# A change to a kernel

A Trainium2 kernel in raw Bass. Each change is traced through the code before it is run; then its result is given, and at the end why.

## The inputs

From the reference program:

~~~python
D_MODEL = 1024
BATCH = 1
SEQ = 512
DEPTH = 2
CHUNK = 64
N_MIXERS = 2
HEAD_SIZE = 64
N_HEADS = D_MODEL // HEAD_SIZE
D_FF = 4 * D_MODEL
CONV_WIDTH = 3
D_DECAY_LORA = 64
D_AAA_LORA = 64
D_MV_LORA = 32
D_GATE_LORA = 160
N_CONV_LAYERS = (DEPTH + 1) // 2
N_RWKV_LAYERS = DEPTH // 2
N_VRES = max(N_RWKV_LAYERS - 1, 0)
N_MOD = 6
NORM_EPS = 1e-6
GN_EPS = 64e-5
N_A_LAYERS = DEPTH // 2
N_B_LAYERS = DEPTH - N_A_LAYERS
GDN_HEADS = 8
GDN_DK = 128
GDN_DV = 128
GDN_KDIM = GDN_HEADS * GDN_DK
GDN_VDIM = GDN_HEADS * GDN_DV
QKV_DIM = 2 * GDN_KDIM + GDN_VDIM
GDN_PROJ_DIM = QKV_DIM + GDN_VDIM + 2 * GDN_HEADS
CONV_WIDTH_2 = 4
SB_HEADS = 8
SB_DH = D_MODEL // SB_HEADS
SB_DIM = SB_HEADS * SB_DH
Q_BLOCK = 128
D_FF_2 = -(-8 * D_MODEL // (3 * 256)) * 256
EPS = 1e-6
_drawn_inputs = setup_inputs
def setup_inputs(seed=0):
    out = dict(first_inputs(seed))
    for name, value in second_inputs(seed + 1).items():
        if name != "x":
            out[name + "_2"] = value
    return out
def setup_inputs(seed=0):
    import zlib
    import numpy as np
    out = dict(_drawn_inputs(seed))
    spreads = {}
    factors = {'rw_w1': 8.0,
     'rw_w2': 8.0,
     'rw_a0': 7.363,
     'rw_a1': 7.137,
     'rw_a2': 7.176,
     'rw_k_k': 2.97,
     'rw_ln_w': 7.011,
     'rw_ln_b': 8.0,
     'attn_norm_2': 5.245,
     'ffn_norm_2': 5.213,
     'gdn_o_gain_2': 8.0,
     'kv_norm_2': 24.507,
     'k_gain_2': 24.186,
     'sb_q_gain_2': 23.656}
    for name, (base, spread) in spreads.items():
        noise = np.random.default_rng([zlib.crc32(name.encode()), seed]).standard_normal(out[name].shape)
        drawn = base * np.exp(spread * noise) if base else spread * noise
        out[name] = __import__('jax').numpy.asarray(drawn.astype(out[name].dtype))
    for name, factor in factors.items():
        out[name] = (out[name] * factor).astype(out[name].dtype)
    return out
~~~

## The kernel

This version passes the check below. Parts that the changes do not touch are left out, as marked.

~~~python
from contextlib import ExitStack
import numpy as np
import concourse.bass as bass
from concourse import mybir
from concourse.alu_op_type import AluOpType as ALU
F32 = mybir.dt.float32
F32R = mybir.dt.float32r
ACT = mybir.ActivationFunctionType
SCRATCH = 4096
P = 128
T = 512
KT = 8
D = 1024
COLS = {}
def _cols():
    at = 0
# ... lines 17 to 20 left out
        COLS[name] = (at, n)
        at += n
    return at
NCOL = _cols()
# ... lines 25 to 32 left out
        parts.append(np.ascontiguousarray(np.broadcast_to(a, (P, a.shape[1])), dtype=np.float32))
# ... lines 34 to 91 left out
    def up(self, *step):
        self.n += 1
        if not self.final and step in self.value:
            raise ValueError(f"{self.handle.name} {step} counted twice")
        if self.final and self.value.get(step) != self.n:
            raise ValueError(f"{self.handle.name} {step} counted otherwise")
        self.value[step] = self.n
        return self.handle, 1
    def at(self, *step):
        return self.handle, (self.value[step] if self.final else 1)
# ... lines 102 to 105 left out
    def use(self, key, tally, *step, hold=False):
        while self.n % len(self.tiles) in self.held:
            self.n += 1
        i = self.n % len(self.tiles)
        self.n += 1
        if hold:
            self.held.add(i)
        if key in self.turn:
            raise ValueError(f"{key} planned twice")
        self.turn[key] = (i, self.last[i], tally)
        self.last[i] = (tally, step)
    def let_go(self, key):
        self.held.discard(self.turn[key][0])
    def tile(self, key):
        return self.tiles[self.turn[key][0]]
    def free(self, key):
        _, last, tally = self.turn[key]
        return last[0].at(*last[1]) if last else (tally.handle, 0)
class Nothing:
    def then_inc(self, sem, n):
        return self
# ... lines 127 to 133 left out
    def wait_ge(self, sem, value):
        pass
# ... lines 136 to 138 left out
    def wait_ge(self, sem, value):
        if self.reached.get(sem.name, 0) < value:
            self.reached[sem.name] = value
            self.e.wait_ge(sem, value)
# ... lines 143 to 161 left out
def build(nc, x, cols, crow, tab, w, lo2, out):
    ctx = ExitStack()
    with ctx:
        at = [SCRATCH + 128]
# ... lines 166 to 171 left out
        X = place("X", [P, KT, T], F32)
        hh_at = at[0]
        HH = place("HH", [P, KT, T], F32R)
        HL = place("HL", [P, KT, T], F32R)
# ... lines 176 to 183 left out
        CC = place("CC", [P, NCOL], F32)
        TB = place("TB", [P, NMAIN], F32)
        MOD = place("MOD", [P, 96], F32)
        ADA = place("ADA", [P, 4, 512], F32)
        EX = place("EX", [P, 512], F32)
        RST = place("RST", [P, T], F32)
        ACC = place("ACC", [P, T], F32)
        TMP = place("TMP", [P, 2, T], F32)
        SM = place("SM", [P, 64], F32)
        row_at = at[0]
        CROW = place("CROW", [P, D], F32)
# ... lines 195 to 200 stand in the diff
            a, n = COLS[name]
            assert i < n
            return CC[:, a + i:a + i + 1]
        EPS = {1e-6: 0, 64e-5: 1, 1e-12: 2}
        def eps_col(v):
            a, _ = TAB["eps"]
            return TB[:, a + EPS[v]:a + EPS[v] + 1]
# ... lines 208 to 210 left out
        def modcol(layer, which, k):
            a = 48 * layer + 8 * which + k
            return MOD[:, a:a + 1]
        PS = [ctx.enter_context(nc.psum_tensor(f"ps{i}", [P, 512], F32)) for i in range(8)]
        def semaphore(name):
            return ctx.enter_context(nc.semaphore(name))
        s_cols, s_row, s_tab = semaphore("s_cols"), semaphore("s_row"), semaphore("s_tab")
        s_x = [semaphore(f"s_x{i}") for i in range(4)]
        s_st = [semaphore(f"s_st{i}") for i in range(3)]
        s_ad = [semaphore(f"s_ad{i}") for i in range(8)]
# ... lines 221 to 225 left out
        mm, norm_mm = tally("dense_summed"), tally("norm_summed")
        scan_mm, gdn_mm, att_mm = tally("scan_summed"), tally("gdn_summed"), tally("att_summed")
        hi, half, out_act = tally("weight_high"), tally("input_high"), tally("out_activated")
        norm_act, square = tally("norm_activated"), tally("squared")
        scan_act, gdn_act, att_act = tally("scan_activated"), tally("gdn_activated"), tally("att_activated")
        lo, ada = tally("weight_low"), tally("modulation_summed")
        norm_vec, out_vec, res = tally("norm_vector"), tally("out_vector"), tally("residual_added")
        scan_vec, gdn_vec, att_vec = tally("scan_vector"), tally("gdn_vector"), tally("att_vector")
        took, scaled = tally("input_read"), tally("weight_scaled")
        sumsq, scan_pool, gdn_pool = tally("squares_added"), tally("scan_pool"), tally("gdn_pool")
        att_pool = tally("att_pool")
        sched = order()
        chunk = [pos for pos, (name, _) in enumerate(sched) if name != "ada"]
# ... lines 239 to 243 left out
        J = {"conv_in": runs("cin", 0, 12), "conv_out": runs("cout", 0, 4), "r": runs("rkv", 0, 4),
# ... lines 245 to 276 left out
        big, sml, tmp = Ring(PS[0:4]), Ring(PS[4:8]), Ring([TMP[:, 0, :], TMP[:, 1, :]])
# ... lines 278 to 280 left out
        def sync_load(e, pos):
            name, i = sched[pos]
            _, kt, c = STREAM[name]
            if pos >= 3:
                before, b = sched[pos - 3]
                if before == "ada":
                    e.wait_ge(*ada.at(2 * b + 1))
                else:
                    e.wait_ge(*lo.at(number[before, b]))
# ... lines 290 to 298 left out
        def vector_low(e, j, part=0, parts=1):
            pos = chunk[j]
            _, kt, c = shape(j)
            n = kt * c
            cut = slice(n * part // parts, n * (part + 1) // parts)
            e.wait_ge(*hi.at(j))
            o = e.tensor_tensor(WL[:, j % 3, cut], ST[:, pos % 3, cut], WH[:, j % 3, cut].bitcast(F32),
                                ALU.subtract)
            if part == parts - 1:
                o.then_inc(*lo.up(j))
        def scalar_take(e, key):
            for pos in take[key]:
                if sched[pos][0] != "ada":
                    scalar_high(e, number[sched[pos]])
        def vector_take(e, key):
            for pos in take[key]:
                name, i = sched[pos]
                if name == "ada":
                    vector_sums(e, pos, i)
                else:
                    if name == "lwa":
                        vector_scale(e, pos)
                    vector_low(e, number[sched[pos]])
        def vector_scale(e, pos):
            tile = ST[:, pos % 3, :].rearrange("p (k c) -> p k c", k=KT)
            e.wait_ge(*landed(pos))
            e.wait_ge(s_cols, 16)
            for c, n, tag in ((P, 1, "W"), (P + 64, 4, "A")):
                a = COLS["mu"][0] + 8 * n
                part = tile[:, :, c:c + 64]
                e.tensor_tensor(part, part, CC[:, a:a + 8][:, :, None].broadcast_to((P, KT, 64)),
                                ALU.mult).then_inc(*scaled.up(tag))
            e.wait_ge(*scaled.at("A"))
            e.tensor_tensor(tile[:, :, 0:P], tile[:, :, 0:P], tile[:, :, P:2 * P],
                            ALU.subtract).then_inc(*scaled.up("rest"))
        def halves(j):
            _, kt, c = shape(j)
# ... lines 336 to 342 stand in the diff
                                   scale=1.0, scalar=col("ada_b", f), op0=ALU.mult, op1=ALU.add,
                                   accum_out=MOD[:, f:f + 1]).then_inc(*ada.up(f))
        def vector_sums(e, pos, n):
# ... lines 346 to 352 stand in the diff
            e.wait_ge(s_cols, 16)
            e.wait_ge(*ada.at(a + 7))
            e.scalar_tensor_tensor(out=SM[:, s:s + 8], in0=MOD[:, a:a + 8], scalar=1.0, in1=CC[:, g:g + 8],
                                   op0=ALU.add, op1=ALU.mult).then_inc(*norm_vec.up(tag, "gain"))
        def plan_squares(tag):
            for k in range(1, KT):
                plan_square(tag, k)
        def plan_square(tag, k):
            if k == KT - 1 and tag != "final":
                tmp.use(("square", tag, k), norm_mm, tag)
# ... lines 363 to 366 left out
        def sums_of(tag):
            return EX if tag == "attn0" else ACC
        def scalar_square(e, tag, k):
            for t in squares_of(tag):
                scale = 1.0
                if t == "attn0":
                    scale = SM[:, 56 + k:57 + k]
# ... lines 374 to 376 left out
                e.activation(tmp.tile(("square", t, k)) if k else sums_of(t)[:, :], X[:, k, :], ACT.Square,
                             scale=scale).then_inc(*square.up(t, k))
# ... lines 379 to 388 left out
        def scalar_both(e):
            g = CC[:, COLS["final_g"][0]:COLS["final_g"][0] + 8]
            e.wait_ge(*norm_vec.at("both", "v"))
            e.activation(SM[:, 48:56], SM[:, 56:64], ACT.Ln).then_inc(*norm_act.up("both", "ln"))
            e.wait_ge(*norm_act.at("both", "ln"))
            e.activation(SM[:, 48:56], SM[:, 48:56], ACT.Exp, scale=-0.5).then_inc(*norm_act.up("both", "exp"))
        def vector_both(e):
            a, b = COLS["final_g"][0], COLS["attn_norm"][0]
            g, v, r, t = CC[:, a:a + 8], SM[:, 56:64], SM[:, 48:56], SM[:, 16:24]
            e.wait_ge(s_cols, 16)
            e.tensor_tensor(v, g, g, ALU.mult).then_inc(*norm_vec.up("both", "g2"))
            e.wait_ge(*norm_vec.at("both", "g2"))
            e.tensor_scalar(v, v, 1e-6, None, ALU.add).then_inc(*norm_vec.up("both", "v"))
            yield
            e.wait_ge(*norm_act.at("both", "exp"))
            e.tensor_tensor(t, r, r, ALU.mult).then_inc(*norm_vec.up("both", "r2"))
            e.wait_ge(*norm_vec.at("both", "r2"))
            e.tensor_tensor(t, t, v, ALU.mult).then_inc(*norm_vec.up("both", "r"))
            e.wait_ge(*norm_vec.at("both", "r"))
            e.tensor_scalar(t, t, -0.5, 1.5, ALU.mult, ALU.add).then_inc(*norm_vec.up("both", "s"))
            e.wait_ge(*norm_vec.at("both", "s"))
            e.tensor_tensor(t, t, r, ALU.mult).then_inc(*norm_vec.up("both", "rstd"))
            e.wait_ge(*norm_vec.at("both", "rstd"))
            e.tensor_tensor(v, v, t, ALU.mult).then_inc(*norm_vec.up("both", "root"))
            e.tensor_tensor(r, g, CC[:, b:b + 8], ALU.mult).then_inc(*norm_vec.up("both", "gain"))
            yield
        def plan_rms(tag):
            sml.use(("rms", tag), norm_vec, tag, "r")
            tmp.use(("rms", tag), norm_vec, tag, "rstd")
        def tensor_rms(e, tag, sums=ACC):
# ... lines 419 to 421 left out
            e.wait_ge(*sml.free(("rms", tag)))
            o = e.matmul(sml.tile(("rms", tag))[:, :], tb("ones"), sums[:, :], start=True, stop=last)
# ... lines 424 to 427 left out
            o.then_inc(*norm_mm.up(tag))
        def scalar_rsqrt(e, into, ps, scale, eps, step, *key):
            n = into.shape[0]
            e.activation(into, ps, ACT.Ln, scale=scale, bias=eps_col(eps)[0:n]).then_inc(*step.up(*key, "ln"))
            e.wait_ge(*step.at(*key, "ln"))
            e.activation(into, into, ACT.Exp, scale=-0.5).then_inc(*step.up(*key, "exp"))
        def vector_rsqrt(e, into, also, ps, scale, eps, step, *key):
# ... lines 435 to 440 left out
            e.scalar_tensor_tensor(out=into, in0=also, scalar=1.5, in1=into, op0=ALU.add,
                                   op1=ALU.mult).then_inc(*step.up(*key, "rstd"))
        def scalar_rms(e, tag, eps=1e-6):
            e.table("natural_log_exp_and_others")
            e.wait_ge(*norm_mm.at(tag))
            scalar_rsqrt(e, RST[:, :], sml.tile(("rms", tag))[:, :], 1.0 / D, eps, norm_act, tag)
        def vector_rms(e, tag, eps=1e-6):
            e.wait_ge(*norm_act.at(tag, "exp"))
# ... lines 449 to 457 left out
        def vector_split(e, tag, gcol, bcol, of=None, ks=range(KT)):
            def low(k):
                e.wait_ge(*half.at(tag, k))
                t = tmp.tile(("split", tag, k))
                if bcol:
                    e.scalar_tensor_tensor(out=HL[:, k, :], in0=t, scalar=bcol(k), in1=HH[:, k, :].bitcast(F32),
                                           op0=ALU.add, op1=ALU.subtract).then_inc(*norm_vec.up(tag, "lo", k))
                else:
                    e.tensor_tensor(HL[:, k, :], t, HH[:, k, :].bitcast(F32),
                                    ALU.subtract).then_inc(*norm_vec.up(tag, "lo", k))
            e.wait_ge(s_cols, 16)
            e.wait_ge(*norm_vec.at(of or tag, "rstd"))
            for k in ks:
                e.wait_ge(*tmp.free(("split", tag, k)))
                e.scalar_tensor_tensor(out=tmp.tile(("split", tag, k)), in0=X[:, k, :], scalar=gcol(k),
                                       in1=RST[:, :], op0=ALU.mult,
                                       op1=ALU.mult).then_inc(*norm_vec.up(tag, "t", k))
# ... lines 475 to 479 left out
        def scalar_split(e, tag, bcol, free, of=None, ks=range(KT)):
            if free and not of:
                e.wait_ge(*mm.at(*free))
            for k in ks:
# ... lines 484 to 486 left out
                e.activation(HH[:, k, :], tmp.tile(("split", tag, k)), ACT.Identity,
                             bias=bcol(k) if bcol else 0.0).then_inc(*half.up(tag, k))
# ... lines 489 to 515 left out
        def tensor_dense(e, tag, H, L, high, low, after=None, hooked=True, begun=(0,), norm=None, first=0):
            for n, j in enumerate(J[tag]):
# ... lines 518 to 520 left out
                e.wait_ge(*lo.at(j))
# ... lines 522 to 538 left out
        def vector_residual(e, tag, gcol, layer, which, then=None):
            for m, ks in residual_turns(tag, then):
# ... lines 541 to 546 left out
                if gcol:
                    e.wait_ge(*ada.at(48 * layer + 8 * which + m))
                    e.scalar_tensor_tensor(out=X[:, m, :], in0=ps[:, :], scalar=gcol(m), in1=X[:, m, :],
                                           op0=ALU.mult, op1=ALU.add).then_inc(*res.up(tag, m))
                else:
                    e.tensor_tensor(X[:, m, :], X[:, m, :], ps[:, :], ALU.add).then_inc(*res.up(tag, m))
                for k in ks[1]:
                    vector_low_input(e, then, k)
        def vector_low_input(e, tag, k):
            e.wait_ge(*half.at(tag, k))
            e.scalar_tensor_tensor(out=HL[:, k, :], in0=X[:, k, :], scalar=UNSCALED[tag](k),
                                   in1=HH[:, k, :].bitcast(F32), op0=ALU.mult,
                                   op1=ALU.subtract).then_inc(*norm_vec.up(tag, "lo", k))
        UNSCALED = {"ffn0": lambda k: col("ffn_norm", k), "ffn1": lambda k: col("ffn_norm", 8 + k),
                    "kv": lambda k: col("kv_norm", k), "attn1": lambda k: col("attn_norm", 8 + k)}
# ... lines 562 to 575 left out
                if squares or then:
                    e.wait_ge(*res.at(tag, m))
                if squares:
                    scalar_square(e, squares, m)
                for k in ks[1]:
                    scalar_high_input(e, then, k, mm.at(*before) if before else mm.at(tag, 7))
        def scalar_high_input(e, tag, k, free):
            e.wait_ge(*free)
# ... lines 584 to 589 stand in the diff
                for m in (2 * n, 2 * n + 1):
                    if m % 6 in (0, 2):
                        big.use(("conv_in", m), out_act, "conv_in", m)
                        tmp.use(("gate", m), out_vec, "u", m + 1)
                    elif m % 6 in (1, 3):
                        big.use(("conv_in", m), out_vec, "u", m)
                    else:
                        big.use(("conv_in", m), out_vec, "y", m)
            plan_residual("conv_out", "mlp0")
        def conv_high(k):
# ... lines 600 to 616 stand in the diff
        def scalar_conv(e):
            for k in range(KT):
                e.wait_ge(s_x[k // 2], 16)
# ... lines 620 to 631 stand in the diff
            scalar_high(e, 2)
            for n, j in enumerate(J["conv_in"]):
                scalar_take(e, ("take", j))
                for m in (2 * n, 2 * n + 1):
                    k = 2 * (m // 6) + m % 2
                    if m % 6 in (0, 2):
                        e.wait_ge(*mm.at("conv_in", m))
                        e.wait_ge(*tmp.free(("gate", m)))
                        e.activation(tmp.tile(("gate", m)), big.tile(("conv_in", m))[:, :],
# ... lines 641 to 689 stand in the diff
                for m in (2 * n, 2 * n + 1):
                    ps = big.tile(("conv_in", m))
                    f = m % 2 if m % 6 > 3 else m % 6 // 2
                    k = 2 * (m // 6) + f
                    e.wait_ge(*mm.at("conv_in", m))
                    if m % 6 in (1, 3):
                        e.wait_ge(*out_act.at("conv_in", m - 1))
                        e.wait_ge(*scan_pool.at("pad"))
# ... lines 698 to 704 left out
                        e.tensor_scalar(CV[:, f, :], U[:, f, 0:T], col("conv_w", k), None,
                                        ALU.mult).then_inc(*out_vec.up("c0", m))
                        for q in (1, 2):
                            e.wait_ge(*out_vec.at(f"c{q - 1}", m))
                            e.scalar_tensor_tensor(out=CV[:, f, :], in0=U[:, f, q:q + T],
                                                   scalar=col("conv_w", 8 * q + k), in1=CV[:, f, :], op0=ALU.mult,
                                                   op1=ALU.add).then_inc(*out_vec.up(f"c{q}", m))
                    elif m % 6 in (4, 5):
                        e.wait_ge(*out_vec.at("c2", 6 * (m // 6) + 1 + 2 * f))
                        e.tensor_tensor(CV[:, f, :], CV[:, f, :], ps[:, :],
                                        ALU.mult).then_inc(*out_vec.up("y", m))
                        e.wait_ge(*out_act.at("conv_hi", k))
                        e.tensor_tensor(GL[:, k, :], CV[:, f, :], GH[:, k, :].bitcast(F32),
# ... lines 718 to 727 stand in the diff
            for f in (KT + k, k):
                e.dma_start(W0[:, f, :], w["ada"][f // 2, :, D * (f % 2):D * (f % 2) + D]).then_inc(s_ad[k], 16)
        def plan_up(tag):
            for n, j in enumerate(J[tag]):
                plan_take(j)
                for m in (2 * n, 2 * n + 1):
                    big.use((tag, m), out_act, tag, "relu", m)
# ... lines 735 to 739 left out
        def scalar_up(e, tag, before):
            for n, j in enumerate(J[tag]):
                scalar_take(e, ("take", j))
                for m in (2 * n, 2 * n + 1):
# ... lines 744 to 751 left out
                    e.activation(GH[:, m, :], t, ACT.Identity).then_inc(*out_act.up(tag, "high", m))
        def vector_up(e, tag):
            for n, j in enumerate(J[tag]):
                vector_take(e, ("take", j))
                for m in (2 * n, 2 * n + 1):
                    e.wait_ge(*out_act.at(tag, "high", m))
                    e.tensor_tensor(GL[:, m, :], tmp.tile((tag, m)), GH[:, m, :].bitcast(F32),
                                    ALU.subtract).then_inc(*out_vec.up(tag, m))
# ... lines 760 to 765 left out
        def tensor_mlp(e, a):
            tensor_rms(e, f"mlp{a}")
            for g in range(2):
                tensor_dense(e, f"up{a}{g}", HH, HL, split_high(f"mlp{a}"), split_low(f"mlp{a}"))
                tensor_dense(e, f"down{a}{g}", GH, GL, up_high(f"up{a}{g}"), up_low(f"up{a}{g}"))
        def scalar_mlp(e, a, before, then):
# ... lines 772 to 774 left out
            scalar_split(e, f"mlp{a}", lambda k: modcol(a, 3, k), before)
# ... lines 776 to 778 left out
        def vector_mlp(e, a):
# ... lines 780 to 784 left out
            vector_split(e, f"mlp{a}", lambda k: SM[:, s + k:s + k + 1], lambda k: modcol(a, 3, k))
            for g in range(2):
                vector_up(e, f"up{a}{g}")
                next(both, None)
                vector_residual(e, f"down{a}{g}", lambda m: modcol(a, 5, m), a, 5)
# ... lines 790 to 799 left out
        def scalar_gate(e, tag, before, norm):
            for n, j in enumerate(J[tag]):
# ... lines 802 to 806 left out
                e.activation(t, t, ACT.Silu).then_inc(*out_act.up(tag, "silu", n))
                e.wait_ge(*out_vec.at(tag, "value", n))
                e.wait_ge(*mm.at(*before))
                e.activation(GH[:, n, :], t, ACT.Identity).then_inc(*out_act.up(tag, "high", n))
        def vector_gate(e, tag, norm):
            for n, j in enumerate(J[tag]):
                vector_take(e, ("take", j))
                if n == 0 and norm:
                    vector_rms(e, norm)
                    e.wait_ge(*norm_vec.at(norm, "rstd"))
# ... lines 817 to 821 left out
                e.wait_ge(*out_act.at(tag, "silu", n))
                e.tensor_tensor(t, t, RST[:, :], ALU.mult).then_inc(*out_vec.up(tag, "rescaled", n))
# ... lines 824 to 828 left out
                e.tensor_tensor(GL[:, n, :], t, GH[:, n, :].bitcast(F32),
                                ALU.subtract).then_inc(*out_vec.up(tag, "low", n))
# ... lines 831 to 888 left out
        def tensor_lora(e):
# ... lines 890 to 892 left out
            e.wait_ge(*lo.at(j))
            e.wait_ge(*big.free(("lora", 0)))
            for k in range(KT):
                e.wait_ge(*half.at("h", k))
# ... lines 897 to 900 left out
                e.wait_ge(*norm_vec.at("h", "lo", k))
# ... lines 902 to 907 left out
            e.wait_ge(*lo.at(j))
            for i in (2, 3):
                e.wait_ge(*big.free(("lora", i)))
            for k in range(KT):
                e.wait_ge(*half.at("mixG", k))
# ... lines 913 to 916 left out
                e.wait_ge(*norm_vec.at("mixG", "lo", k))
# ... lines 918 to 937 left out
        def scalar_projections(e):
# ... lines 939 to 941 left out
            for k in range(KT):
                e.wait_ge(*norm_vec.at("ht", k))
                e.activation(HT[:, k, 1:T + 1], tmp.tile(("ht", k)), ACT.Identity,
                             bias=modcol(1, 0, k)).then_inc(*half.up("ht", k))
                e.wait_ge(*half.at("ht", k))
                e.wait_ge(*scan_pool.at("first"))
                e.activation(PH[:, k, :], HT[:, k, :], ACT.Identity).then_inc(*half.up("h", k))
# ... lines 949 to 968 left out
        def vector_mix(e, tag, n):
            def low(k):
                e.wait_ge(*half.at("mix" + tag, k))
                if tag == "G":
                    e.wait_ge(*read("h", ("lora", 0), min(k + 1, KT - 1)))
                e.tensor_tensor(HL[:, k, :], tmp.tile(("split", "mix" + tag, k)), HH[:, k, :].bitcast(F32),
                                ALU.subtract).then_inc(*norm_vec.up("mix" + tag, "lo", k))
            for k in range(KT):
                e.wait_ge(*scan_pool.at("diff", k))
                e.wait_ge(*tmp.free(("split", "mix" + tag, k)))
                e.scalar_tensor_tensor(out=tmp.tile(("split", "mix" + tag, k)), in0=VV[:, k, :],
                                       scalar=col("mu", 8 * n + k), in1=HT[:, k, 1:T + 1], op0=ALU.mult,
                                       op1=ALU.add).then_inc(*norm_vec.up("mix" + tag, "t", k))
# ... lines 982 to 984 left out
        def vector_projections(e):
            vector_gain(e, "rwkv", 16, 1, 1, 24)
            vector_rms(e, "rwkv")
            e.wait_ge(*norm_vec.at("rwkv", "rstd"))
            def low(k):
                e.wait_ge(*half.at("h", k))
                e.tensor_tensor(PL[:, k, :], HT[:, k, :], PH[:, k, :].bitcast(F32),
                                ALU.subtract).then_inc(*norm_vec.up("h", "lo", k))
            for k in range(KT):
                e.wait_ge(*tmp.free(("ht", k)))
                e.scalar_tensor_tensor(out=tmp.tile(("ht", k)), in0=X[:, k, :], scalar=SM[:, 24 + k:25 + k],
                                       in1=RST[:, :], op0=ALU.mult, op1=ALU.mult).then_inc(*norm_vec.up("ht", k))
# ... lines 997 to 1011 left out
        def pool_projections(e):
            e.wait_ge(*mm.at("down01", 7))
            e.memset(HT[:, :, 0:1], 0.0).then_inc(*scan_pool.up("first"))
            e.wait_ge(*scan_pool.at("first"))
            for k in range(KT):
                e.wait_ge(*half.at("ht", k))
                e.tensor_tensor(VV[:, k, :], HT[:, k, 0:T], HT[:, k, 1:T + 1],
                                ALU.subtract).then_inc(*scan_pool.up("diff", k))
# ... lines 1020 to 1159 left out
        def tensor_pre(e, m):
# ... lines 1161 to 1181 left out
            for g in range(2):
                ps = prep_b.tile(("gb", m, g))
                e.wait_ge(*scan_vec.at("a", m))
                e.wait_ge(*scan_pool.at("b", m))
# ... lines 1186 to 1209 left out
                o = e.matmul(prep_b.tile(("at", m))[rows(hh), 64 * c:64 * c + 64], RI[b][rows(hh), c, 128:192],
                             tb("idk", rows(hh)), start=True, stop=True)
# ... lines 1212 to 1243 left out
        def scalar_pre(e, m):
# ... lines 1245 to 1249 left out
            e.activation(T0, pre_b(m).tile(("w", m))[:, :], ACT.Sigmoid,
                         bias=col("w0", m)).then_inc(*scan_act.up("sg", m))
            e.wait_ge(*scan_mm.at("a", m))
            e.activation(T5, pre_b(m).tile(("a", m))[:, :], ACT.Sigmoid,
                         bias=col("a0", m)).then_inc(*scan_act.up("ao", m))
# ... lines 1255 to 1276 left out
            e.activation(RH[b][:, :, 64:128], h64(prep_b.tile(("at", m))[:, :]),
                         ACT.Copy).then_inc(*scan_act.up("at", m))
# ... lines 1279 to 1356 left out
            e.tensor_tensor(TT[b][:, :, :], BG[b][:, :, 128:192], over(tb2("up"), 8),
                            ALU.mult).then_inc(*scan_vec.up("t00", m))
# ... lines 1359 to 1813 left out
        def tensor_project(e, h):
            for n, j in enumerate(J[f"gin{h}"]):
                wh, wl = halves(j)
                for r in (2 * n, 2 * n + 1):
                    ps, c0 = pro_b.tile(("raw", h, r)), P * (r % 2)
# ... lines 1819 to 2004 left out
        def scalar_head(e, h):
            S = SETS[h % 2]
            QK, VG, SQ, SK, WT, OT = S["qk"], S["v"], S["e"], S["w"], S["w"], S["e"]
# ... lines 2008 to 2124 left out
            e.tensor_tensor(TTh[:, :, :], AL[:, :, 64:128], bc(tg2("up")), ALU.mult).then_inc(*gdn_vec.up("t00", h))
# ... lines 2126 to 2278 left out
        def vector_out(e, k):
            e.wait_ge(*half.at("o", k))
            e.tensor_tensor(HL[:, k, :], OF[:, k, :], HH[:, k, :].bitcast(F32),
                            ALU.subtract).then_inc(*norm_vec.up("o", "lo", k))
            yield
        def vector_gdn(e):
# ... lines 2285 to 2303 left out
            e.wait_ge(*norm_vec.at("final", "rstd"))
# ... lines 2305 to 2310 left out
            e.tensor_copy(GC[:, 32:64], sml.tile(("betas",))[:, 0:32]).then_inc(*gdn_vec.up("betas"))
            e.tensor_copy(GC[:, 0:32], sml.tile(("gc",))[:, 0:32])
            e.tensor_copy(GC[:, 64:128], sml.tile(("gc",))[:, 64:128]).then_inc(*gdn_vec.up("columns"))
            e.wait_ge(*gdn_vec.at("columns"))
# ... lines 2315 to 2337 left out
        SQ = place("SQ", [P, 2, T], F32, ar_at + 49152)
# ... lines 2339 to 2341 left out
        NORMED = {"kk": (KS, "k_gain"), "qq": (QS, "q_gain")}
# ... lines 2343 to 2348 left out
        RCOL = MOD[:, 0:4]
# ... lines 2350 to 2381 left out
        def tensor_norm(e, tag, m):
            e.wait_ge(*att_act.at(tag, "square", m))
            e.wait_ge(*sml.free((tag, m)))
            e.matmul(sml.tile((tag, m))[:, :], tb("ones"), SQ[:, m % 2, :], start=True,
                     stop=True).then_inc(*att_mm.up(tag, m))
        def scalar_norm(e, tag, m):
# ... lines 2388 to 2392 left out
            e.activation(into, into, ACT.Exp, scale=-0.5).then_inc(*att_act.up(tag, m, "exp"))
# ... lines 2394 to 2398 left out
        def vector_norm(e, tag, m):
            into, rstd, s = NORMED[tag][0], SQ[:, m % 2, :], tmp.tile((tag, m))
            e.wait_ge(*att_act.at(tag, m, "exp"))
            e.tensor_tensor(s, s, rstd, ALU.mult).then_inc(*att_vec.up(tag, m, "r"))
# ... lines 2403 to 2406 left out
            e.scalar_tensor_tensor(out=rstd, in0=s, scalar=1.5, in1=rstd, op0=ALU.add,
                                   op1=ALU.mult).then_inc(*att_vec.up(tag, m, "rstd"))
            e.wait_ge(*att_vec.at(tag, m, "rstd"))
            e.tensor_tensor(into[:, m, :], into[:, m, :], rstd, ALU.mult).then_inc(*att_vec.up(tag, "normed", m))
# ... lines 2411 to 2425 left out
        def vector_normed(e, tag):
            into, gain = NORMED[tag]
            for n, j in enumerate(J[tag]):
                vector_take(e, ("take", j))
                for m in (2 * n, 2 * n + 1):
# ... lines 2431 to 2437 left out
                    e.tensor_scalar(into[:, m, :], big.tile((tag, m))[:, :], col(gain), None,
                                    ALU.mult).then_inc(*att_vec.up(tag, "gain", m))
# ... lines 2440 to 2466 left out
        def scalar_attend(e):
            for t in range(len(ATTEND) + 5):
# ... lines 2469 to 2474 left out
                for h, j in unit(t):
# ... lines 2476 to 2483 left out
                    e.activation(Z, ps[:, 0:w_], ACT.Identity, scale=SCALE).then_inc(*att_act.up("z", h, j))
                    if h > 3:
                        e.wait_ge(*att_mm.at("rest", h - 4, 0))
                    e.activation(L, ps[:, 0:w_], ACT.Abs, scale=SCALE).then_inc(*att_act.up("abs", h, j))
                    e.wait_ge(*att_act.at("abs", h, j))
                    e.activation(L, L, ACT.Exp, scale=-1.0).then_inc(*att_act.up("abs exp", h, j))
                    e.wait_ge(*att_act.at("abs exp", h, j))
                    e.activation(L, L, ACT.Ln, bias=1.0).then_inc(*att_act.up("ln", h, j))
                for h, j in unit(t - 5):
                    if j == 0:
                        e.wait_ge(*att_mm.at("o", h, 0))
                        e.activation(HH[:, h, :], out_b.tile(("o", h))[:, :], ACT.Copy).then_inc(*att_act.up("high", h))
        def vector_attend(e):
            for t in range(len(ATTEND) + 6):
# ... lines 2498 to 2521 left out
                for h, j in unit(t - 6):
                    if j == 0:
                        e.wait_ge(*att_act.at("high", h))
                        e.tensor_tensor(HL[:, h, :], out_b.tile(("o", h))[:, :], HH[:, h, :].bitcast(F32),
                                        ALU.subtract).then_inc(*att_vec.up("low", h))
# ... lines 2527 to 2530 left out
        def tensor_sb(e):
            tensor_dense(e, "kk", HH, HL, split_high("kv"), split_low("kv"),
                         lambda m: tensor_norm(e, "kk", m - 1) if m else None, norm="sb")
            for n, j in enumerate(J["vv"]):
                wh, wl = halves(j)
                e.wait_ge(*lo.at(j))
                for i in range(4 * n, 4 * n + 4):
                    ps, ts = big.tile(("vv", i)), slice(P * (i % 4), P * (i % 4) + P)
                    e.wait_ge(*big.free(("vv", i)))
                    if i == 0:
                        e.wait_ge(*norm_vec.at("sb", "rstd"))
                        e.wait_ge(*sml.free(("rcol",)))
# ... lines 2543 to 2560 left out
        def scalar_sb(e):
            scalar_normed(e, "kk")
            for n, j in enumerate(J["vv"]):
                scalar_take(e, ("take", j))
                for i in range(4 * n, 4 * n + 4):
# ... lines 2566 to 2572 left out
                    e.activation(VT[:, i % 4, 256 * n:256 * n + 256], big.tile(("vv", i))[:, 0:256], ACT.Identity,
                                 scale=RCOL[:, i % 4:i % 4 + 1]).then_inc(*out_act.up("vv", i))
# ... lines 2575 to 2578 left out
            e.wait_ge(*lo.at(number["so", 1]))
            scalar_attend(e)
            scalar_residual(e, "so", "ffn1", "ffn1")
        def vector_sb(e):
            vector_normed(e, "kk")
            for n, j in enumerate(J["vv"]):
                vector_take(e, ("take", j))
                if n == 0:
                    e.wait_ge(*att_mm.at("rcol"))
                    e.tensor_copy(RCOL, sml.tile(("rcol",))[:, 0:4]).then_inc(*att_vec.up("rcol"))
# ... lines 2589 to 2628 left out
        def scalar_program(e):
            e.dma_start(X[:, 0:2, :], x[:, 0:2, :]).then_inc(s_x[0], 16)
            e.dma_start(X[:, 4:6, :], x[:, 4:6, :]).then_inc(s_x[2], 16)
# ... lines 2632 to 2657 left out
        def sync_program(e):
            e.dma_start(X[:, 2:4, :], x[:, 2:4, :]).then_inc(s_x[1], 16)
            e.dma_start(X[:, 6:8, :], x[:, 6:8, :]).then_inc(s_x[3], 16)
            e.dma_start(CROW[:, :], crow).then_inc(s_row, 16)
            e.dma_start(CC[:, :], cols).then_inc(s_cols, 16)
# ... lines 2663 to 2666 left out
            for pos in range(3, len(sched)):
                if sched[pos] == ("lwa", 0):
                    e.wait_ge(*ada.at(95))
# ... lines 2670 to 2684 left out
            for m in range(KT):
                e.wait_ge(*res.at("dn11", m))
                e.dma_start(out[:, m, :], X[:, m, :]).then_inc(s_out, 16)
# ... lines 2688 to 2708 left out
def layout(inputs):
    def vec(a):
        return np.asarray(a).reshape(-1, P).T
    def chunks(a, c=256):
        a = np.asarray(a)
        k, n = a.shape
        return np.ascontiguousarray(a.reshape(k // P, P, n // c, c).transpose(2, 1, 0, 3)).reshape(n // c, P, -1)
# ... lines 2716 to 2719 left out
    g = {k: np.asarray(v) for k, v in inputs.items()}
    cols = {
        "c": vec(g["c"]), "norm_g": vec(g["norm_g"]), "final_g": vec(g["final_g"]), "ada_b": vec(g["ada_b"]),
        "conv_w": vec(g["conv_w"]), "mu": vec(g["rw_mu"]), "w0": vec(g["rw_w0"]), "a0": vec(g["rw_a0"]),
        "k_k": vec(g["rw_k_k"]), "k_a": vec(g["rw_k_a"]), "r_k": vec(g["rw_r_k"]), "ln_w": vec(g["rw_ln_w"]),
        "ln_b": vec(g["rw_ln_b"]), "attn_norm": vec(g["attn_norm_2"]), "ffn_norm": vec(g["ffn_norm_2"]),
        "kv_norm": vec(g["kv_norm_2"]), "gconv": vec(g["gdn_conv_w_2"]), "o_gain": vec(g["gdn_o_gain_2"]),
        "k_gain": vec(g["k_gain_2"]), "q_gain": vec(g["sb_q_gain_2"]), "a_log": rowpad(g["gdn_a_log_2"][0]),
# ... lines 2728 to 2734 stand in the diff
    parts = []
    for q in range(4):
        a, b = 256 * q, 256 * q + P
        for f in (a, b):
            parts += [cin[:, 1024 + f:1024 + f + P], cin[:, 2048 + f:2048 + f + P]]
        parts.append(cin[:, a:a + 256])
    rkv = g["rw_w_rkv"][0]
# ... lines 2742 to 2752 left out
    w = {
# ... lines 2754 to 2760 left out
        "ada": ada, "gu": cat(*[gu(a) for a in g["ffn_w_gu_2"]]), "dn": cat(*[m2(a, 11) for a in g["ffn_w_down_2"]]),
# ... lines 2762 to 2764 left out
    return {
        "x": g["x"][0].T.reshape(KT, P, T).transpose(1, 0, 2), "cols": packed, "tab": tables(),
        "lo2": lo2, "crow": np.broadcast_to(g["c"].reshape(1, D), (P, D)), **{"w_" + k: v for k, v in w.items()},
    }
def kernel(**inputs):
# ... lines 2770 to 2778 left out
    return np.ascontiguousarray(y.transpose(1, 0, 2).reshape(D, T).T).reshape(1, T, D)
~~~

## The check

Each version is built for the chip and then run in the instruction-level simulator with its race detector on. The run must end, and the outputs must be finite and agree with the reference within bounds. A version can fail by a data race, a semaphore race, a deadlock, NaN or inf, wrong values, a read of memory that it has not written, or a refusal by the build. The simulator fills memory that was never written with NaN and refuses most reads of bytes that still belong to an earlier tile.

## Change 1, to the kernel above

~~~diff
--- before.py
+++ after.py
@@ -195,6 +195,7 @@
         assert at[0] <= 229368, at[0]
         W0 = place("W0", [P, 16, D], F32, ar_at)
         HX = place("HX", [P, KT, T], F32, hh_at + 16384)
+        CSIL = EX[:, 0:KT]
         U = place("U", [P, 2, T + 2], F32, ar_at + 32768 + 16384)
         CV = place("CV", [P, 2, T], F32, ar_at + 32768 + 16384 + 8192)
         def col(name, i=0):
@@ -336,7 +337,7 @@
             return (WH[:, j % 3, 0:kt * c].rearrange("p (k c) -> p k c", k=kt),
                     WL[:, j % 3, 0:kt * c].rearrange("p (k c) -> p k c", k=kt))
         def modulation(e, f, tile, before):
-            d = f // KT % 2 if f < 2 * KT else f % 2
+            d = f % 2
             if before is not None:
                 e.wait_ge(*ada.at(before))
             e.tensor_tensor_reduce(out=ADA[:, 2 * d:2 * d + 2, :], in0=tile, in1=CROW[:, :].rearrange("p (a b) -> p a b", a=2),
@@ -346,7 +347,7 @@
             tile = ST[:, pos % 3, :].rearrange("p (f a b) -> p f a b", f=2, a=2)
             e.wait_ge(*landed(pos))
             for q in range(2):
-                modulation(e, 2 * n + q, tile[:, q], 2 * n + q - 2 if n > KT else (KT - 1, 2 * KT - 1)[q])
+                modulation(e, 2 * n + q, tile[:, q], 2 * n + q - 2)
         def vector_gain(e, tag, g0, layer, which, s):
             a = 48 * layer + 8 * which
             g = COLS["norm_g"][0] + g0
@@ -584,6 +585,7 @@
             e.activation(HH[:, k, :], X[:, k, :], ACT.Identity, scale=UNSCALED[tag](k)).then_inc(*half.up(tag, k))
         def plan_conv():
             plan_rms("conv")
+            sml.use(("shift",), norm_act, "shift", KT - 1)
             plan_split("conv")
             for n, j in enumerate(J["conv_in"]):
                 plan_take(j)
@@ -600,17 +602,28 @@
             return out_act.at("conv_hi", k)
         def conv_low(k):
             return out_vec.at("conv_lo", k)
+        def tensor_shift(e, k):
+            e.wait_ge(s_ad[k], 32)
+            for q in range(KT):
+                o = e.matmul(sml.tile(("shift",))[:, k:k + 1], W0[:, k, P * q:P * q + P], CSIL[:, q:q + 1],
+                             start=(q == 0), stop=(q == KT - 1))
+            o.then_inc(*norm_mm.up("shift", k))
         def tensor_conv(e):
             e.wait_ge(s_tab, 16)
             e.wait_ge(*sml.free(("rms", "conv")))
             e.wait_ge(*norm_vec.at("conv", "sum", KT - 1))
             e.matmul(sml.tile(("rms", "conv"))[:, :], tb("ones"), ACC[:, :], start=True,
                      stop=True).then_inc(*norm_mm.up("conv"))
+            e.wait_ge(*norm_act.at("silu columns"))
+            e.wait_ge(*sml.free(("shift",)))
+            tensor_shift(e, 0)
             high, low = split_high("conv"), split_low("conv")
             for n, ks in ((0, range(3)), (1, range(3)), (0, (3,)), (1, (3,)), (0, (4,)), (1, (4,)), (0, (5,)),
                           (1, (5,)), (0, (6,)), (1, (6,)), (0, (7,)), (1, (7,))):
-                e.wait_ge(*lo.at(J["conv_in"][n]))
                 for k in ks:
+                    if n == 0 and k + 1 < KT:
+                        tensor_shift(e, k + 1)
+                    e.wait_ge(*lo.at(J["conv_in"][n]))
                     tensor_group(e, "conv_in", n, [2 * n, 2 * n + 1], k, HH, HL, high, low)
             tensor_dense(e, "conv_in", HH, HL, high, low, first=2)
             tensor_dense(e, "conv_out", GH, GL, conv_high, conv_low)
@@ -620,12 +633,22 @@
                 e.activation(HX[:, k, :] if k else ACC[:, :], X[:, k, :], ACT.Square).then_inc(*square.up("conv", k))
             e.wait_ge(s_row, 16)
             e.activation(CROW[:, :], CROW[:, :], ACT.Silu).then_inc(*norm_act.up("silu"))
+            e.wait_ge(s_cols, 16)
+            c0 = COLS["c"][0]
+            e.activation(CSIL, CC[:, c0:c0 + KT], ACT.Silu).then_inc(*norm_act.up("silu columns"))
             scalar_rms(e, "conv")
             scalar_high(e, 0)
             for k in range(KT):
-                e.wait_ge(*scan_pool.at("xr", k))
-                e.wait_ge(*norm_vec.at("conv", "gain", k))
-                e.activation(HH[:, k, :], HX[:, k, :], ACT.Identity, scale=SM[:, 8 + k:9 + k],
+                g = col("norm_g", k)
+                e.wait_ge(*ada.at(KT + k))
+                e.activation(SM[:, 8 + k:9 + k], MOD[:, 8 + k:9 + k], ACT.Identity, scale=g,
+                             bias=g).then_inc(*norm_act.up("gain", k))
+                e.wait_ge(*norm_mm.at("shift", k))
+                e.activation(MOD[:, k:k + 1], sml.tile(("shift",))[:, k:k + 1], ACT.Identity,
+                             bias=col("ada_b", k)).then_inc(*norm_act.up("shift", k))
+                e.wait_ge(*norm_act.at("shift", k))
+                e.wait_ge(*norm_vec.at("conv", "t", k))
+                e.activation(HH[:, k, :], tmp.tile(("split", "conv", k)), ACT.Identity,
                              bias=modcol(0, 0, k)).then_inc(*half.up("conv", k))
                 if k == 2:
                     scalar_high(e, 1)
@@ -641,49 +664,45 @@
                                      ACT.Copy).then_inc(*out_act.up("conv_in", m))
                     elif m % 6 in (4, 5):
                         e.wait_ge(*out_vec.at("y", m))
-                        e.wait_ge(*ada.at(KT - 1))
+                        e.wait_ge(*norm_mm.at("shift", KT - 1))
                         e.activation(GH[:, k, :], CV[:, m % 2, :], ACT.Identity).then_inc(*out_act.up("conv_hi", k))
             scalar_residual(e, "conv_out", "mlp0")
-        def vector_first(e, k, f):
+        def vector_first(e, k):
             e.wait_ge(*norm_act.at("silu"))
             e.wait_ge(s_cols, 16)
             e.wait_ge(s_ad[k], 32)
-            modulation(e, f, W0[:, f, :].rearrange("p (a b) -> p a b", a=2), f - 1 if k else None)
-        def vector_first_gain(e, k):
-            g = COLS["norm_g"][0] + k
-            e.wait_ge(*ada.at(k))
-            e.scalar_tensor_tensor(out=SM[:, 8 + k:9 + k], in0=MOD[:, 8 + k:9 + k], scalar=1.0, in1=CC[:, g:g + 1],
-                                   op0=ALU.add, op1=ALU.mult).then_inc(*norm_vec.up("conv", "gain", k))
+            modulation(e, KT + k, W0[:, KT + k, :].rearrange("p (a b) -> p a b", a=2), KT + k - 2 if k > 1 else None)
+        def vector_first_low(e, k):
+            e.wait_ge(*half.at("conv", k))
+            e.wait_ge(*norm_act.at("shift", k))
+            e.scalar_tensor_tensor(out=HL[:, k, :], in0=tmp.tile(("split", "conv", k)), scalar=modcol(0, 0, k),
+                                   in1=HH[:, k, :].bitcast(F32), op0=ALU.add,
+                                   op1=ALU.subtract).then_inc(*norm_vec.up("conv", "lo", k))
         def vector_conv(e):
             for k in range(1, KT):
                 e.wait_ge(*square.at("conv", k))
                 if k > 1:
                     e.wait_ge(*norm_vec.at("conv", "sum", k - 1))
                 e.tensor_tensor(ACC[:, :], ACC[:, :], HX[:, k, :], ALU.add).then_inc(*norm_vec.up("conv", "sum", k))
-            vector_first(e, 0, KT)
-            vector_first(e, 0, 0)
-            vector_first_gain(e, 0)
+            vector_first(e, 0)
             vector_rms(e, "conv")
-            vector_first(e, 1, KT + 1)
-            vector_low(e, 0)
+            vector_first(e, 1)
+            e.wait_ge(*norm_vec.at("conv", "rstd"))
             for k in range(KT):
-                t = tmp.tile(("split", "conv", k))
                 e.wait_ge(*tmp.free(("split", "conv", k)))
-                e.wait_ge(*scan_pool.at("xr", k))
-                e.wait_ge(*norm_vec.at("conv", "gain", k))
-                e.tensor_scalar(t, HX[:, k, :], SM[:, 8 + k:9 + k], modcol(0, 0, k), ALU.mult,
-                                ALU.add).then_inc(*norm_vec.up("conv", "t", k))
-                if 0 < k < KT - 1:
-                    vector_first(e, k + 1, KT + k + 1)
-                e.wait_ge(*half.at("conv", k))
-                e.wait_ge(*norm_vec.at("conv", "t", k))
-                e.tensor_tensor(HL[:, k, :], t, HH[:, k, :].bitcast(F32),
-                                ALU.subtract).then_inc(*norm_vec.up("conv", "lo", k))
-                if k < KT - 1:
-                    vector_first(e, k + 1, k + 1)
-                    vector_first_gain(e, k + 1)
-                if k == 2:
+                e.wait_ge(*norm_act.at("gain", k))
+                e.scalar_tensor_tensor(out=tmp.tile(("split", "conv", k)), in0=X[:, k, :], scalar=SM[:, 8 + k:9 + k],
+                                       in1=RST[:, :], op0=ALU.mult,
+                                       op1=ALU.mult).then_inc(*norm_vec.up("conv", "t", k))
+                if k == 0:
+                    vector_low(e, 0)
+                else:
+                    vector_first_low(e, k - 1)
+                if k == 3:
                     vector_low(e, 1)
+                if k + 2 < KT:
+                    vector_first(e, k + 2)
+            vector_first_low(e, KT - 1)
             vector_low(e, 2)
             for n, j in enumerate(J["conv_in"]):
                 vector_take(e, ("take", j))
@@ -718,10 +737,7 @@
                                         ALU.subtract).then_inc(*out_vec.up("conv_lo", k))
             vector_residual(e, "conv_out", lambda m: modcol(0, 2, m), 0, 2)
         def pool_conv(e):
-            e.wait_ge(*norm_vec.at("conv", "rstd"))
-            for k in range(KT):
-                e.tensor_tensor(HX[:, k, :], X[:, k, :], RST[:, :], ALU.mult).then_inc(*scan_pool.up("xr", k))
-            e.wait_ge(*ada.at(KT - 1))
+            e.wait_ge(*ada.at(2 * KT - 1))
             e.memset(U[:, :, 0:2], 0.0).then_inc(*scan_pool.up("pad"))
             pool_squares(e, "mlp0")
         def load_first(e, k):
@@ -2728,7 +2744,8 @@
         "dt_bias": rowpad(g["gdn_dt_bias_2"][0]),
     }
     packed = np.concatenate([cols[n] for n in COLS], axis=1).astype(np.float32, copy=False)
-    ada = g["ada_w"].transpose(0, 2, 1).reshape(48, 2, P, D).transpose(0, 2, 1, 3).reshape(48, P, 2 * D)
+    ada = g["ada_w"].transpose(0, 2, 1).reshape(48, 2, P, D).transpose(0, 2, 1, 3).reshape(48, P, 2 * D).copy()
+    ada[0:4] = g["ada_w"][0][:, 0:D].reshape(KT, P, 4, 2, P).transpose(2, 1, 3, 0, 4).reshape(4, P, 2 * D)
     def cat(*a):
         return np.concatenate(a, axis=0)
     cin = g["conv_w_in"][0]
~~~

### Trace

1. Hunks in order.
- `CSIL = EX[:, 0:KT]`: eight fp32 columns of EX, a new alias.
- `modulation`: ADA half becomes `f % 2`.
- `vector_sums`: predecessor becomes `2 * n + q - 2`.
- `plan_conv`: one more `sml` turn, `("shift",)`, released by norm_act ("shift", 7).
- `tensor_shift` and `tensor_conv`: eight N=1 matmuls per k, from W0 and CSIL into column k of the shift bank, counted on norm_mm.
- `scalar_conv`: silu of the columns, gain into SM[8+k], shift into MOD[k], and HH from tmp.
- `vector_first`, `vector_first_low`, `vector_conv`: only f = 8..15 are reduced on VectorE, and tmp holds X·gain·RST.
- `pool_conv`: the `xr` products go, and the pad waits on ada 15.
- `layout`: ada[0:4] is re-laid for matmul.

2. Does the re-laid weight match the matmul? The reshape gives indices (q, p, i, j, o), and the transpose gives (i, p, j, q, o), so each block is [P, 2, 8, 128] flattened to [P, 2048]. `load_first` for f = k takes `w["ada"][f // 2, :, D * (f % 2):...]`, so W0[p, k, 128q+o] = ada_w[0][128q+p, 128k+o]. `vec(g["c"])` puts c[128q+p] in column q. Summed over q and p, column k holds shift value 128k+o on partition o, and `bias=col("ada_b", k)` is added on reading. The `.copy()` precedes the assignment. Blocks 4 and up keep the old layout for f ≥ 8. The values are right.

3. Are the new operands legal? lhsT is F32 [128,128] in SBUF, rhs F32 [128,1] in SBUF, and the output is one fp32 PSUM column. ScalarE reads PSUM with an SBUF bias. The gain activation computes g·MOD + g with [P,1] operands, as intended. `scalar_conv` waits `s_cols` 16 before reading CC. CSIL is written by ScalarE and published by ("silu columns"), on which TensorE waits before its first use. Legal and written first.

4. Does the ADA alternation hold? First trips: f = 8 uses half 0 with no predecessor, f = 9 uses half 1 with none, and f = 10 waits ada 8 on half 0. Last: f = 15 waits 13. The first ordinary n is 8 (the old special case `n > KT` points there): f = 16 waits 14 on half 0, and 17 waits 15 on half 1. In the printed lines, the waits on ada KT−1 have all been replaced. This agrees.

5. Do aliases of W0 get overwritten early? W0 has 16 rows of 4096 bytes. U starts at 49152, row 12, and CV at 57344, row 14. Those rows are read only by VectorE modulation, and the pad waits `ada.at(2 * KT - 1)`, after f = 15. Shift reads rows 0..7; the GH write waits `norm_mm.at("shift", KT - 1)`, after the last of those reads. HX starts at hh_at+16384, which is HL. VectorE reads HX in the sums, and the HL writes wait half("conv", k), which descends from norm_mm("conv") and so from sum 7. Ordered.

6. Can the four queues block one another? Vector trip 0: f = 8 and 9 are reduced before the loop, so ScalarE can make gain 0. t0 is written, then `vector_low(e, 0)`, then f = 10. Trip 1: gain 1 needs half 0, which needs shift 0 (issued before the loop) and t0. Then lo 0. Trip 2 needs the tmp slot of split 0, freed by lo 0 if `plan_split` (left out) releases on "lo"; the rms turn fills the other slot first and its rstd is waited.

7. TensorE side: shift 1 is issued before group (0,0), shift 2 before (0,1), shift 3 before (0,2). The n=1 groups then need lo of chunk 1, issued at vector trip 3. Trip 3 needs gain 3, on ScalarE after half 2 and `scalar_high(e, 1)`; half 2 needs shift 2, already issued. Shift 4 precedes group (0,3), and half 4 needs it; shift 7 precedes group (0,6). The last trip k = 7 issues no shift, and `vector_first_low(e, KT - 1)` follows the loop. lo k needs t(k+1), whose gain ScalarE issues right after half k, before the wait on shift k+1. No cycle.

8. Do the accumulation groups in the shift bank break each other? Column k's eight matmuls run consecutively, with start at q = 0 and stop at q = 7. Start of column k+1 clears has_written bits over the bank × quadrants, but column k is already finished, and the Trainium skill's PSUM page says that the data stay. Sums survive.

9. Is the shift bank safe between engines? The turns are rms→PS[4] and shift→PS[5] if the ring starts at 0; in any case all eight columns share one bank over all 128 partitions. TensorE issues `tensor_shift(e, 0)`, then for n=0, k=0 `tensor_shift(e, k + 1)`, which waits only `e.wait_ge(s_ad[k], 32)` for s_ad[1]. ScalarE, after `norm_mm.at("shift", 0)`, reads `sml.tile(("shift",))[:, 0:1]`. Nothing makes shift 1's matmuls wait for norm_act ("shift", 0).

10. Could another wait order them indirectly? `sml.free(("shift",))` is taken once, before column 0. The `lo.at(...)` wait stands after shift 1. Group (0,0) waits half 0, which follows the scalar read of column 0, but it is issued after shift 1, so it orders only shift 2. In the other direction, ScalarE waits `ada.at(KT + k)` and norm_mm shift 0, neither of which descends from shift 1. Middle trip: shift 4 is held behind group (0,2), so behind half 2, yet ScalarE reads column 3 after shift 3 with no tie to shift 4. Last trip: the read of column 6 against shift 7's writes is equally free. So for k = 0..6, the TensorE write of column k+1 and the ScalarE read of column k are unordered.

11. Do disjoint columns excuse it? The PSUM page says that a TensorE write and a ScalarE read in one bank × quadrant collide even at disjoint columns, with an error and wrong reads, and that guarding must be by bank. The bytes differ, so a detector that looks only at bytes would stay quiet; one that looks at banks reports it. Here the write of the next column is free to fall on the read.

12. Remaining places. MOD[k] for k < 8 is written by ScalarE; `vector_first_low` waits norm_act ("shift", k) and ScalarE waits the same before its bias read. SM[8+k] is published by ("gain", k). In the printed lines, no wait on the removed `xr` or norm_vec ("conv", "gain") remains. Other early uses of EX are left out.

13. Weighing: layout, aliases, tmp turns and queue order hold on the printed lines. The one fault is the shared shift bank, where TensorE runs one column ahead of ScalarE with no wait between. The forecast is a PSUM bank conflict, counted as a data race; the doubt is whether disjoint columns are flagged.

Verdict before the run: it fails with a data race (chance of passing: 35 in 100).

### Result

The version failed with a data race.

~~~text
PsumBankConflict: PSUM bank conflict (core 0): PE WRITE(ps5) and the earlier Activation READ(ps5) both use PSUM bank 5, partitions 0-31, and nothing orders them: the earlier instruction is Activation instruction #18 and engine PE is only synchronized with Activation instructions through #13.
Prior Instruction I-725 : ACT Activation wait:S[norm_summed]>=2 out=[dt.float32@MOD_59_set:[[96, 128], [1, 1]]] in=[dt.float32@ps5_set:[[512, 128], [1, 1]], dt.float32@CC_57_set+48:[[413, 128], [1, 1]], 1, 0] func=ActivationFunctionType.Identity  update:S[norm_activated]++1
Current Instruction I-8285 :  PE Matmult wait:S[s_ad1]>=32 out=[dt.float32@ps5_set+1:[[512, 128], [1, 1]]] in=[dt.float32@EX_61_set:[[512, 128], [1, 1]], dt.float32@W0_67_set+1024:[[16384, 128], [1, 128]]] start_tensor_calc=True stop_tensor_calc=False tile_size=(128, 128) tile_position=(0, 0) 
~~~

## Trying a fix

Steps 9 to 11 found it: instruction #18 is ScalarE's read of shift column 0 in ps5; I-8285, under S[s_ad1]>=32, is column 1's first matmul, at ps5+1. PE was synchronized only through #13. Each `tensor_shift` after the first must wait for the previous column's read.

~~~diff
--- before.py
+++ after.py
@@ -604,4 +604,6 @@
             return out_vec.at("conv_lo", k)
         def tensor_shift(e, k):
+            if k:
+                e.wait_ge(*norm_act.at("shift", k - 1))
             e.wait_ge(s_ad[k], 32)
             for q in range(KT):
~~~

Column k's writes now follow the read of column k - 1, and each read already waits for its own matmuls, so the bank alternates. The new risk is a cycle. The read of column k - 1 needs its gain and the high half of k - 2, whose column and product precede the waiting matmuls; chunk 1's low half is needed only by later n=1 groups. No count or space changes. Left-out lines and values not yet compared remain the doubt. Chance of passing: 86 in 100.

The patched version passed the check.

The pass confirms that one wait on `norm_act` per later column closes the conflict and that the four queues do not block. The overlap that it removes, column k's matmuls beside the read of column k - 1, is the one that the bank rule forbids. The forecast says chunk 1's low half "is needed only by later n=1 groups", which is too narrow. The n=1 groups of k = 0 to 2 stand before columns 4 to 7 in TensorE's queue, so those columns wait for it too, and `sync_load` also waits on `lo.at` before reusing a stream slot. Columns 4 to 7 close no cycle with it, since the VectorE lines up to `vector_low(e, 1)` need no shift column after column 2. The patched version was not run on a chip.

## Why change 1 failed

The deciding rule comes from the Trainium skill's PSUM page and from the simulator's check: two engines must be kept apart by bank × quadrant, and disjoint columns do not help. Before the change nothing needed guarding here. VectorE reduced all sixteen first values from W0 in SBUF into MOD, and no PSUM bank held a shift.

A chip is exposed too: the page reports `PSUM_COLLISION` and wrong reads where a TensorE write and a ScalarE read overlap. Whether these two short accesses would meet in time was not run.

The trace in hindsight. The forecast was right, and steps 9 to 11 decided it: one bank, one `free` wait, shift 1 tied only to s_ad[1]. Step 9's conditional placing of the shift turn in PS[5] agrees with the run. Step 11's doubt, whether disjoint columns are flagged, is settled: they are.

Step 6 leaned on the left-out `plan_split`, and step 12 left other early uses of EX open. The patched version changes neither, and it passed, so the check met no fault there. Step 7's finding of no cycle still holds with the added wait.

To carry over. When several results are packed into columns of one PSUM tile, check that each matmul into that bank and each read of it by another engine in the same quadrants are ordered one way or the other: the matmul waits for the read, or the read waits for the matmul. The conflict is by bank and quadrant, so disjoint columns do not excuse a missing wait.
